# A change to a kernel

A Trainium2 kernel in Tile for eight cores. Each change is traced through the code before it is run; then its result is given, and at the end why.

## The inputs

From the reference program:

~~~python
D_MODEL = 1024
BATCH = 1
SEQ = 256
DEPTH = 2
POOL_WINDOWS = (2, 4, 8, 16)
N_POOL_GROUPS = 4
POOL_GROUP_DIM = 64
POOL_WIDTH = N_POOL_GROUPS * POOL_GROUP_DIM
DIFF_HEADS = 6
DIFF_HEAD_DIM = 64
DIFF_V_DIM = 2 * DIFF_HEAD_DIM
DIFF_QK = 2 * DIFF_HEADS * DIFF_HEAD_DIM
DIFF_WIDTH = DIFF_HEADS * DIFF_V_DIM
DIFF_QBLOCK = 128
CONV_CH = 256
CONV_WIDTH = 31
MOBA_HEADS = 6
MOBA_HEAD_DIM = 128
MOBA_WIDTH = MOBA_HEADS * MOBA_HEAD_DIM
MOBA_BLOCK = 256
MOBA_TOPK = 3
MOBA_QCHUNK = 16
MIX_WIDTH = POOL_WIDTH + DIFF_WIDTH
AB_IN = POOL_WIDTH + 2 * DIFF_QK + DIFF_WIDTH
CD_IN = 2 * CONV_CH + 3 * MOBA_WIDTH
D_FF = -(-8 * D_MODEL // (3 * 256)) * 256
N_AB = (DEPTH + 1) // 2
N_CD = DEPTH // 2
EPS = 1e-6
NEG = -1e30
kernel_name = "hybrid_pool_diffattn_conformer_moba_trunk"
_drawn_inputs = setup_float32
def setup_float32(seed: int = 0) -> dict:
    key = jax.random.key(0)
    ks = jax.random.split(key, 20)
    f32 = jnp.float32
    def nrm(k, shape, s):
        return jax.random.normal(k, shape, f32) * s
    return {
        "x": nrm(ks[0], (BATCH, SEQ, D_MODEL), 1.0),
        "norm_mix_g": 1.0 + nrm(ks[1], (DEPTH, D_MODEL), 0.02),
        "norm_ffn_g": 1.0 + nrm(ks[2], (DEPTH, D_MODEL), 0.02),
        "norm_final_g": 1.0 + nrm(ks[3], (D_MODEL,), 0.02),
        "ab_w_in": nrm(ks[4], (N_AB, D_MODEL, AB_IN), D_MODEL ** -0.5),
        "ab_w_out": nrm(ks[5], (N_AB, MIX_WIDTH, D_MODEL), MIX_WIDTH ** -0.5),
        "pool_w": nrm(ks[6], (N_AB, N_POOL_GROUPS, POOL_GROUP_DIM, POOL_GROUP_DIM), POOL_GROUP_DIM ** -0.5),
        "pool_scale": 1.0 + nrm(ks[7], (N_AB, POOL_WIDTH), 0.02),
        "diff_lambda": nrm(ks[8], (N_AB, 4, DIFF_HEAD_DIM), 0.1),
        "diff_subln_g": 1.0 + nrm(ks[9], (N_AB, DIFF_V_DIM), 0.02),
        "cd_w_in": nrm(ks[10], (N_CD, D_MODEL, CD_IN), D_MODEL ** -0.5),
        "cd_w_out": nrm(ks[11], (N_CD, MIX_WIDTH, D_MODEL), MIX_WIDTH ** -0.5),
        "conv_w": nrm(ks[12], (N_CD, CONV_WIDTH, CONV_CH), CONV_WIDTH ** -0.5),
        "conv_b": nrm(ks[13], (N_CD, CONV_CH), 0.02),
        "conv_ln_g": 1.0 + nrm(ks[14], (N_CD, CONV_CH), 0.02),
        "conv_ln_b": nrm(ks[15], (N_CD, CONV_CH), 0.02),
        "ffn_w_gate": nrm(ks[16], (DEPTH, D_MODEL, D_FF), D_MODEL ** -0.5),
        "ffn_w_up": nrm(ks[17], (DEPTH, D_MODEL, D_FF), D_MODEL ** -0.5),
        "ffn_w_down": nrm(ks[18], (DEPTH, D_FF, D_MODEL), D_FF ** -0.5),
    }
def setup_float32(seed=0):
    import zlib
    import numpy as np
    out = dict(_drawn_inputs(seed))
    spreads = {}
    factors = {'norm_ffn_g': 3.253,
     'norm_final_g': 3.013,
     'pool_scale': 7.182,
     'diff_subln_g': 3.933,
     'conv_b': 5.781,
     'conv_ln_g': 8.0,
     'conv_ln_b': 8.0}
    for name, (base, spread) in spreads.items():
        noise = np.random.default_rng([zlib.crc32(name.encode()), seed]).standard_normal(out[name].shape)
        drawn = base * np.exp(spread * noise) if base else spread * noise
        out[name] = __import__('jax').numpy.asarray(drawn.astype(out[name].dtype))
    for name, factor in factors.items():
        out[name] = (out[name] * factor).astype(out[name].dtype)
    return out
def setup_inputs():
    return {k: jnp.asarray(v).astype(jnp.bfloat16) for k, v in setup_float32(0).items()}
~~~

## The kernel

This version passes the check below.

~~~python
import heapq
import numpy as np
import ml_dtypes
import concourse.bass as bass
from concourse import mybir
AF = mybir.ActivationFunctionType
ALU = mybir.AluOpType
AX = mybir.AxisListType
BF = mybir.dt.bfloat16
F32 = mybir.dt.float32
ALL = ("core_a", "core_b", "hbm")
EPS = 1e-6
WINDOWS = (2, 4, 8, 16)
def input_shard_spec():
    return {
        "ab_w_out": (None, None, ALL),
        "cd_w_out": (None, None, ALL),
        "ffn_w_gate": (None, None, ALL),
        "ffn_w_up": (None, None, ALL),
        "ffn_w_down": (None, ALL, None),
    }
def _bf(a):
    return np.ascontiguousarray(a.astype(ml_dtypes.bfloat16))
def _consts():
    i = np.arange(128)
    ident = np.eye(128, dtype=np.float32)
    mask = np.where(i[None, :] <= i[:, None], 0.0, -1e30).astype(np.float32)
    c1 = _bf(np.concatenate([ident, mask], axis=1))
    bands = []
    s, t = i[:, None], i[None, :]
    for w in WINDOWS:
        inside = ((t - s) >= 0) & ((t - s) < w)
        first = np.where(inside, 1.0 / np.minimum(t + 1, w), 0.0) - ident
        own = np.where(inside, 1.0 / w, 0.0) - ident
        prev = np.where((t + 128 - s) < w, 1.0 / w, 0.0)
        bands += [first, own, prev]
    cband = _bf(np.concatenate(bands, axis=1))
    wide = np.zeros((128, 15 * 128), np.float32)
    wide[:, 7 * 128:8 * 128] = ident
    sel = np.zeros((128, 8, 128), np.float32)
    for p in range(128):
        for c in range(8):
            sel[p, c, (p % 16) * 8 + c] = 1.0
    same = (i[:, None] // 8 == i[None, :] // 8).astype(np.float32)
    spread = (np.arange(8)[:, None] == (i[None, :] % 8)).astype(np.float32)
    return dict(c1=c1, cband=cband, wide=_bf(wide), sel=_bf(sel.reshape(128, 1024)),
                same=np.ascontiguousarray(same), spread=_bf(spread))
HOP, LAND, LATER = 0.13, 2.4, 0.15
LAM = 8.4
START = (3.5, 4.3)
WIN0, WIN0P = (6.5, 7.5), (9.0, 9.8)
DIAG = 10.5
AT = {"y0": (20.0, 22.8), "h0": (0, 0), "r0": (0, 0), "n0": (0, 0),
      "y1": (0, 0), "h1": (0, 0), "r1": (0, 0)}
def kernel(tc, ins, outs):
    nc = tc.nc
    groups = [list(range(8))]
    pid = nc.partition_id()
    cst = {k: nc.inline_tensor(v, name="cst_" + k) for k, v in _consts().items()}
    x = ins["x"][0]
    out = outs[0][0]
    from contextlib import ExitStack
    with ExitStack() as es:
        pool = es.enter_context(tc.sbuf_pool(name="sbuf", bufs=1))
        pa = es.enter_context(tc.psum_pool(name="pacc", bufs=2))
        p1 = es.enter_context(tc.psum_pool(name="pone", bufs=1))
        names = ["y0", "h0", "r0", "n0", "y1", "h1", "o"]
        land = {(n, X): pool.tile([128, 8, 128], BF, name=f"l_{n}_{X}") for n in names for X in (0, 1)}
        for X in (0, 1):
            land["r1", X] = pool.tile([128, 1024], BF, name=f"l_r1_{X}")
            for n in ("h0", "n0", "h1"):
                land[n + "s", X] = pool.tile([128, 8, 1], F32, name=f"l_{n}s_{X}")
        land["first", 0] = pool.tile([128, 8, 1], F32, name="l_first")
        xt = [pool.tile([128, 1024], BF, name=f"x{X}") for X in (0, 1)]
        c1 = pool.tile([128, 256], BF, name="c1")
        vr = pool.tile([8, 128], BF, name="vr")
        nc.sync.dma_start(out=xt[0][:], in_=x[0:128, :])
        nc.scalar.dma_start(out=vr[:], in_=ins["norm_mix_g"][0].rearrange("(k p) -> k p", p=128))
        nc.scalar.dma_start(out=c1[:], in_=cst["c1"][:, :])
        nc.sync.dma_start(out=xt[1][:], in_=x[128:256, :])
        keys = list(land)
        with tc.collective(replica_groups=groups, shared_outs=[land[k][:] for k in keys], sems=len(keys)) as cc:
            sem = dict(zip(keys, cc.sems))
            order = {mybir.EngineType.PE, mybir.EngineType.Activation, mybir.EngineType.DVE, mybir.EngineType.Pool,
                     mybir.EngineType.SP}
            def prog(role):
                with tc.manual_schedule(engines=order):
                    _role(nc, cc, sem, land, pool, pa, p1, ins, cst, xt, c1, vr, x, out, pid, role)
            with tc.If(pid >= 2) as a0:
                prog(2)
            with a0.Else():
                with tc.If(pid == 0) as a1:
                    prog(0)
                with a1.Else():
                    prog(1)
class _Clock:
    def __init__(self):
        self.now, self.last, self.free, self.sent = 0.0, None, {}, {}
        self.pe = self.fill = None
        self.share = 0.0
    def op(self, eng, dur):
        ready = self.now if eng == self.last else self.now + HOP
        gap = ready - self.free.get(eng, 0.0)
        if eng is self.pe and gap > 0.6 and self.fill:
            for _ in range(min(int(gap * self.share / 0.25), 8)):
                self.fill()
        self.now = max(ready, self.free.get(eng, 0.0)) + dur
        self.free[eng] = self.now
        self.last = eng
    def run(self, streams):
        heap = [(t, i, g) for i, (t, g) in enumerate(streams)]
        heapq.heapify(heap)
        while heap:
            t, i, g = heapq.heappop(heap)
            self.now, self.last = t - LATER * (i == 1), None
            try:
                d = next(g)
            except StopIteration:
                continue
            t = self.now
            if d is not None:
                t = max(t, self.sent.get(d, 0.0) + LAND, AT.get(d[0], (0, 0))[d[1]]) if len(d) == 2 else max(t, d[0])
            heapq.heappush(heap, (t + LATER * (i == 1), i, g))
class _Timed:
    def __init__(self, clock, eng, base, per):
        self.clock, self.eng, self.base, self.per = clock, eng, base, per
    def __getattr__(self, name):
        call = getattr(self.eng, name)
        def timed(out, *args, **kw):
            n = 1
            for d in out.shape[1:]:
                n *= d
            dur = self.base + self.per * n
            if kw.get("op") == ALU.pow:
                dur = 0.5
            if kw.get("accum_out") is not None:
                dur += 0.09
            self.clock.op(self.eng, dur)
            return call(out, *args, **kw)
        return timed
def _role(nc, cc, sem, land, pool, pa, p1, ins, cst, xt, c1, vr, x, out, pid, role):
    attn = role == 2
    ck = _Clock()
    PE = _Timed(ck, nc.tensor, 0.005, 0.00048)
    mm, T = PE.matmul, PE.transpose
    ck.pe = nc.tensor
    ck.share = 0.5 if attn else 0.0
    ck.free[nc.tensor] = 1.6 if attn else 8.7
    act = _Timed(ck, nc.scalar, 0.06, 0.00085).activation
    V = _Timed(ck, nc.vector, 0.065, 0.00115)
    G = _Timed(ck, nc.gpsimd, 0.05, 0.0024)
    nc.scalar.preload_act_table_set("exp_and_others")
    def sb(shape, dtype, name):
        return pool.tile(shape, dtype, name=name)
    def acc(X):
        return pa.tile([128, 512], F32, name=f"acc{X}")
    def tr(X):
        return pa.tile([128, 1024], BF, name=f"acc{X}")
    def st(X):
        return p1.tile([128, 512], F32, name=f"st{X}")
    idle = p1.tile([128, 512], F32, name="idle")
    ident, mask = c1[:, 0:128], c1[:, 128:256]
    def own(src):
        return src[:, bass.ds(pid * 128, 128)] if attn else src[:, role * 128:(role + 1) * 128]
    def ld(dst, src):
        nc.sync.dma_start(out=dst, in_=src)
    def rows(src, k0, k1):
        return src[k0 * 128:k1 * 128, :].rearrange("(k p) f -> p k f", p=128)
    w0, w1 = ins["ab_w_in"][0], ins["cd_w_in"][0]
    NW0 = 384 if attn else 128
    NW1 = 384 if attn else 512
    win = [sb([128, 8, NW0], BF, "win0"), sb([128, 8, NW1], BF, "win1")]
    def load_win(l, k0, k1, js=(0, 1, 2)):
        w = (w0, w1)[l]
        if not attn:
            ld(win[l][:, k0:k1, :], rows(w[:, role * 128:(role + 1) * 128] if l == 0 else w[:, 0:512], k0, k1))
            return
        base = (256, 512)[l]
        for j in js:
            ld(win[l][:, k0:k1, j * 128:(j + 1) * 128], rows(w[:, bass.ds(pid * 128 + (base + j * 768 - 256), 128)], k0, k1))
    wo = [sb([128, 8, 128], BF, f"wo{l}") for l in (0, 1)]
    wg = [sb([128, 8, 352], BF, f"wg{l}") for l in (0, 1)]
    wu = [sb([128, 8, 352], BF, f"wu{l}") for l in (0, 1)]
    wd = [sb([128, 3, 1024], BF, f"wd{l}") for l in (0, 1)]
    def load_wo(l):
        for k in (0, 4):
            ld(wo[l][:, k:k + 4, :], rows(ins[("ab_w_out", "cd_w_out")[l]][0], k, k + 4))
    def load_gu(t, name, l, k0, k1, step):
        for k in range(k0, k1, step):
            ld(t[l][:, k:k + step, :], rows(ins[name][l], k, k + step))
    def load_wd(l):
        d = ins["ffn_w_down"][l]
        ld(wd[l][:, 0, :], d[0:128, :])
        ld(wd[l][:, 1, :], d[128:256, :])
        ld(wd[l][0:96, 2, :], d[256:352, :])
    NV = 4 if attn else 74
    if attn:
        load_win(0, 0, 4, (0, 1))
        load_win(0, 4, 8, (0, 1))
        load_win(0, 0, 8, (2,))
    else:
        load_win(0, 0, 4)
        load_win(0, 4, 8)
    vr2 = sb([NV, 128], BF, "vr2")
    if attn:
        lam_r = sb([128, 256], BF, "lam_r")
        ld(lam_r[:], ins["diff_lambda"][0].flatten().partition_broadcast(128))
    else:
        bands = sb([128, 2, 3, 128], BF, "bands")
        ld(bands[:], cst["cband"][:, role * 768:(role + 1) * 768].rearrange("p (g k t) -> p g k t", g=2, k=3))
        pw = sb([128, 128], BF, "pw")
        G.memset(pw[:], 0.0)
        for g in (0, 1):
            ld(pw[g * 64:(g + 1) * 64, g * 64:(g + 1) * 64], ins["pool_w"][0, 2 * role + g])
        for r0, n in ((4, "pool_scale"), (6, "conv_b"), (8, "conv_ln_g"), (10, "conv_ln_b")):
            ld(vr2[r0:r0 + 2, :], ins[n][:, :].rearrange("a (k p) -> (a k) p", p=128))
        ld(vr2[12:74, :], ins["conv_w"][0].rearrange("a (k p) -> (a k) p", p=128))
    ld(vr2[0:1, :], own(ins["norm_ffn_g"][0:1, :]))
    ld(vr2[1:2, :], own(ins["norm_mix_g"][1:2, :]))
    ld(vr2[2:3, :], own(ins["norm_ffn_g"][1:2, :]))
    ld(vr2[3:4, :], ins["diff_subln_g"][:, :])
    xc = sb([128, 2, 128], BF, "xc")
    ld(xc[:], (x[:, bass.ds(pid * 128, 128)] if attn else x[:, role * 128:(role + 1) * 128]).rearrange("(k p) f -> p k f", p=128))
    load_wo(0)
    load_gu(wg, "ffn_w_gate", 0, 0, 8, 4)
    load_gu(wu, "ffn_w_up", 0, 0, 8, 4)
    load_wd(0)
    er = sb([128, 1024], BF, "er")
    sel = sb([128, 8, 128], BF, "sel")
    same = sb([128, 128], F32, "same")
    spread = sb([8, 128], BF, "spread")
    g8 = sb([8, 128], BF, "g8")
    ld(spread[:], cst["spread"][:, :])
    ld(g8[:], ins["norm_final_g"][:].rearrange("(c f) -> c f", f=128))
    gates = []
    def gate(t):
        g = sb([1, 8], t.dtype, f"gate{len(gates)}")
        gates.append(g)
        ld(g[:], t[0:1, 0:8])
    def load_parts():
        for k in range(0, 8, 4):
            for j in range(3) if attn else (0,):
                load_win(1, k, k + 4, (j,))
                yield
        for t, n in ((wo, "cd_w_out"), (wg, "ffn_w_gate"), (wu, "ffn_w_up")):
            for k in range(0, 8, 4):
                ld(t[1][:, k:k + 4, :], rows(ins[n][1 if n[0] == "f" else 0], k, k + 4))
                yield
        d = ins["ffn_w_down"][1]
        for k in (0, 1):
            ld(wd[1][:, k, :], d[k * 128:(k + 1) * 128, :])
            yield
        ld(wd[1][0:96, 2, :], d[256:352, :])
        yield
        wide = cst["wide"]
        ld(er[:], wide[:, bass.ds(896 - pid * 128, 1024)] if attn else wide[:, 896 - role * 128:1920 - role * 128])
        yield
        ld(same[:], cst["same"][:, :])
        ld(sel[:], cst["sel"][:, :].rearrange("p (c m) -> p c m", c=8))
        yield
    parts = load_parts()
    def loads(t, n):
        gate(t)
        for _ in range(n):
            next(parts, None)
    ones = sb([128, 128], BF, "ones")
    V.memset(ones[:], 1.0)
    mhalf = sb([128, 1], F32, "mhalf")
    V.memset(mhalf[:], -0.5)
    identf = sb([128, 128], F32, "identf")
    vec = sb([128, 8], F32, "vec")
    vec2 = sb([128, NV], F32, "vec2")
    gf = sb([128, 128], F32, "gf")
    h = [sb([128, 128], F32, f"h{X}") for X in (0, 1)]
    if attn:
        qz = [sb([128, 2, 128], BF, f"qz{X}") for X in (0, 1)]
        for X in (0, 1):
            V.memset(qz[X][:], 0.0)
        gsub = sb([128, 1], F32, "gsub")
        nlam = sb([128, 1], F32, "nlam")
    else:
        diag = sb([128, 62, 128], BF, "diag")
        wh = sb([128, 62], BF, "wh")
        centre = sb([128, 2, 128], BF, "centre")
        onesf = sb([128, 128], F32, "onesf")
        lnh = sb([128, 4], F32, "lnh")
        V.memset(onesf[:], 1.0)
        V.memset(centre[:, 1, :], -1.0 / 256)
    def send(key, src, **pat):
        ck.sent[key] = ck.now
        inc = cc.remote_dma_broadcast_einops(land[key][:], src, remote_sem=sem[key], **pat)
        cc.wait_inc(sem[key], inc, acquire=[land[key][:]])
    def gather(n, X, src):
        send((n, X), src, repeat="R p f -> S p R f")
    frow = sb([128, 512], BF, "frow")
    G.memset(frow[:], 1.0)
    def fill():
        nc.tensor.matmul(idle[:], ones[:], frow[:], start=True, stop=True)
    ck.fill = fill
    gather("first", 0, mhalf[:, 0:1])
    def powh(m, tag):
        yield
        r = sb([128, 1], F32, tag)
        G.tensor_tensor(r[:], m, mhalf[:], op=ALU.pow)
        yield
        return r
    def setup():
        vp = tr(0)
        T(vp[:, 0:8], vr[:], ident[0:8, 0:8])
        V.tensor_copy(vec[:], vp[:, 0:8])
        V.tensor_copy(identf[:], ident)
        if attn:
            yield (LAM,)
            lp = sb([128, 2, 64], F32, "lp")
            lr = lam_r[:].rearrange("p (a b c) -> p a b c", a=2, b=2)
            V.tensor_tensor(lp[:], lr[:, :, 0, :], lr[:, :, 1, :], op=ALU.mult)
            ls = sb([128, 2], F32, "ls")
            V.tensor_reduce(ls[:], lp[:], axis=AX.X, op=ALU.add)
            le = sb([128, 2], F32, "le")
            act(le[:], ls[:], AF.Exp)
            V.scalar_tensor_tensor(nlam[:], le[:, 1:2], -0.2, le[:, 0:1], op0=ALU.add, op1=ALU.subtract)
    def setup2(X):
        vp = tr(X)
        T(vp[:, 0:NV], vr2[:], ident[0:NV, 0:NV])
        V.tensor_copy(vec2[:], vp[:, 0:NV])
        yield
        for i in (0, 1):
            xcp = tr(X)
            T(xcp[:, 0:128], xc[:, i, :], ident)
            act(h[i][:], xcp[:, 0:128], AF.Copy)
        if attn:
            V.tensor_scalar(gsub[:], vec2[:, 3:4], 0.8, None, op0=ALU.mult)
            return
        V.tensor_scalar(wh[:], vec2[:, 12:74], 0.5, None, op0=ALU.mult)
        V.tensor_scalar(centre[:, 0, :], ident, -1.0 / 256, None, op0=ALU.add)
        V.tensor_scalar(lnh[:], vec2[:, 8:12], 0.5, None, op0=ALU.mult)
    ready = []
    def diags():
        while not ready:
            yield (ck.now + 0.5,)
        def some(eng, j, n):
            eng.tensor_tensor(diag[:, j:j + n, :], ident.unsqueeze(1).to_broadcast([128, n, 128]),
                              wh[:, j:j + n].unsqueeze(2).to_broadcast([128, n, 128]), op=ALU.mult)
        for i in range(13):
            t = ck.now
            some(G, 36 + 2 * i, 2)
            if i < 12:
                ck.now = t
                some(V, 3 * i, 3)
            yield
    def gains():
        gp = acc(1)
        mm(gp[:, 0:128], spread[:], g8[:], start=True, stop=True)
        act(gf[:], gp[:, 0:128], AF.Copy)
        yield
    kT, vS, qTs = [None, None], [None, None], [None, None]
    xT, uS = [None, None], [None, None]
    hb = {}
    first = ((64, 0), (0, 64))
    def publish(n, X, p, col, last=False):
        hg = sb([128, 128], BF, f"hg_{n}{X}")
        V.tensor_scalar(hg[:], p, vec2[:, col:col + 1], None, op0=ALU.mult)
        gather(n, X, hg[:])
        yield
        sq = sb([128, 128], BF, f"sq_{n}{X}")
        act(sq[:], p, AF.Square)
        yield
        ss = acc(X)
        mm(ss[:, 0:1], sq[:], ones[:, 0:1], start=True, stop=True)
        yield
        s1 = sb([128, 1], F32, f"ss_{n}{X}")
        V.tensor_copy(s1[:], ss[:, 0:1])
        gather(n + "s", X, s1[:])
        yield
        if last:
            hb[X] = sb([128, 128], BF, f"hb{X}")
            act(hb[X][:], p, AF.Copy)
        else:
            V.tensor_copy(h[X][:], p)
    def half_rstd(n, X):
        yield n + "s", X
        j = sb([128, 8], F32, f"rj_{n}{X}")
        m = sb([128, 1], F32, f"rm_{n}{X}")
        V.tensor_scalar(j[:], land[n + "s", X][:].rearrange("p r b -> p (r b)"), 4.0 / 1024, 4.0 * EPS,
                        op0=ALU.mult, op1=ALU.add, accum_out=m[:])
        return (yield from powh(m[:], f"rr_{n}{X}"))
    def l0_pre(X):
        sq = sb([128, 1024], BF, f"xsq{X}")
        ss = sb([128, 1], F32, f"xss{X}")
        if X == 0:
            act(sq[:], xt[X][:], AF.Square, accum_out=ss[:])
        ta, tb = tr(X), tr(X)
        for k in range(8):
            t, i = (ta, k) if k < 5 else (tb, k - 5)
            T(t[:, i * 128:(i + 1) * 128], xt[X][:, k * 128:(k + 1) * 128], ident)
        o = xT[X] = sb([128, 8, 128], BF, f"xT{X}")
        V.tensor_tensor(o[:, 0:5, :], ta[:, 0:640].rearrange("p (k t) -> p k t", k=5),
                        vec[:, 0:5].unsqueeze(2).to_broadcast([128, 5, 128]), op=ALU.mult)
        for k in range(5, 8):
            act(o[:, k, :], tb[:, (k - 5) * 128:(k - 4) * 128], AF.Copy, scale=vec[:, k:k + 1])
        if X == 1:
            act(sq[:], xt[X][:], AF.Square, accum_out=ss[:])
        m = sb([128, 1], F32, f"xm{X}")
        V.tensor_scalar(m[:], ss[:], 1.0 / 1024, EPS, op0=ALU.mult, op1=ALU.add)
        return (yield from powh(m[:], f"xr{X}"))
    def qkv(X, src, l, rstd, qscale, kscale):
        w = win[l]
        p, pv = acc(X), acc(X)
        for k in range(8):
            mm(p[:, 0:256], src[:, k, :], w[:, k, 0:256], start=(k == 0), stop=(k == 7))
            if k % 4 == 3:
                yield
        for k in range(8):
            mm(pv[:, 0:128], src[:, k, :], w[:, k, 256:384], start=(k == 0), stop=(k == 7))
        yield
        r = rstd if l == 0 else (yield from rstd)
        qk = sb([128, 256], BF, f"qk{l}{X}")
        V.tensor_scalar(qk[:], p[:, 0:256], r[:], kscale, op0=ALU.mult, op1=ALU.mult)
        yield
        v = vS[X] = sb([128, 128], BF, f"v{l}{X}")
        if kscale == 1.0:
            act(v[:], pv[:, 0:128], AF.Copy, scale=r[:])
        else:
            V.tensor_scalar(v[:], pv[:, 0:128], r[:], kscale, op0=ALU.mult, op1=ALU.mult)
        tk = tr(X)
        T(tk[:, 0:128], qk[:, 128:256], ident)
        tq = tr(X)
        T(tq[:, 0:128], qk[:, 0:128], ident)
        yield
        kT[X] = sb([128, 128], BF, f"kT{l}{X}")
        V.tensor_copy(kT[X][:], tk[:, 0:128])
        ck.now -= 0.2
        if l == 1:
            qT = sb([128, 128], BF, f"qT{l}{X}")
            act(qT[:], tq[:, 0:128], AF.Copy, scale=qscale)
            qTs[X] = [qT[:]]
        else:
            for u in (0, 1):
                rs = slice(u * 64, (u + 1) * 64)
                act(qz[X][rs, u, :], tq[rs, 0:128], AF.Copy, scale=qscale)
            qTs[X] = [qz[X][:, u, :] for u in (0, 1)]
        yield
    def probs(X, subs, res):
        nk = 128 * (X + 1)
        ss = [acc(X) for _ in range(subs)]
        for u in range(subs):
            for kt in range(X + 1):
                o = ss[u][:, kt * 128:(kt + 1) * 128]
                if kt == X:
                    mm(o, ident, mask, start=True, stop=False)
                mm(o, qTs[X][u], kT[kt][:], start=(kt != X), stop=True)
        yield
        nm = sb([128, subs], F32, f"nm{subs}{X}")
        for u in reversed(range(subs)):
            V.tensor_reduce(nm[:, u:u + 1], ss[u][:, 0:nk], axis=AX.X, op=ALU.max, negate=True)
            yield
        for u in reversed(range(subs)):
            P = sb([128, nk], BF, f"P{subs}{u}{X}")
            sm = sb([128, 1], F32, f"sm{subs}{u}{X}")
            act(P[:], ss[u][:, 0:nk], AF.Exp, bias=nm[:, u:u + 1], accum_out=sm[:])
            res[:0] = [(P, sm)]
            yield
    def transposed(a, X, tag):
        n = X + 1
        t = tr(X)
        for j in range(n):
            T(t[:, j * 128:(j + 1) * 128], a[:, j * 128:(j + 1) * 128], ident)
        yield
        o = sb([128, n, 128], BF, tag)
        V.tensor_copy(o[:].rearrange("p a b -> p (a b)"), t[:, 0:n * 128])
        yield
        return o
    def l0_attn(X):
        t0 = ck.now
        r = yield from l0_pre(X)
        ck.now = t0
        yield (WIN0[X],)
        yield from qkv(X, xT[X], 0, r, 0.125, 1.0)
        if X == 1:
            yield from setup2(X)
        res = []
        yield from probs(X, 2, res)
        (P0, s0), (P1, s1) = res
        nk = 128 * (X + 1)
        ri = sb([128, 1], F32, f"ri{X}")
        V.reciprocal(ri[:], s1[:])
        c = sb([128, 1], F32, f"cc{X}")
        V.scalar_tensor_tensor(c[:], ri[:], nlam[:], s0[:], op0=ALU.mult, op1=ALU.mult)
        a = sb([128, nk], BF, f"a{X}")
        V.scalar_tensor_tensor(a[:], P1[:], c[:], P0[:], op0=ALU.mult, op1=ALU.add)
        e0 = sb([128, 1], F32, f"e0{X}")
        V.scalar_tensor_tensor(e0[:], s0[:], EPS, s0[:], op0=ALU.mult, op1=ALU.mult)
        yield
        aT = yield from transposed(a, X, f"aT0{X}")
        o = st(X)
        for kt in range(X + 1):
            mm(o[:, 0:128], aT[:, kt, :], vS[kt][:], start=(kt == 0), stop=(kt == X))
        yield
        sq = sb([128, 128], BF, f"osq{X}")
        ss = sb([128, 1], F32, f"oss{X}")
        act(sq[:], o[:, 0:128], AF.Square, accum_out=ss[:])
        yield
        m = sb([128, 1], F32, f"om{X}")
        V.tensor_scalar(m[:], ss[:], 1.0 / 128, e0[:], op0=ALU.mult, op1=ALU.add)
        rr = yield from powh(m[:], f"orr{X}")
        yield
        y = sb([128, 128], BF, f"y{X}")
        V.tensor_scalar(y[:], o[:, 0:128], rr[:], None, op0=ALU.mult)
        yield
        t = tr(X)
        T(t[:, 0:128], y[:], ident)
        yield
        yT = sb([128, 128], BF, f"yT0{X}")
        V.tensor_scalar(yT[:], t[:, 0:128], gsub[:], None, op0=ALU.mult)
        gather("y0", X, yT[:])
        yield
        loads(yT, (3, 2)[X])
    def l0_pool(X):
        t0 = ck.now
        r = yield from l0_pre(X)
        ck.now = t0
        if X == 0:
            yield from setup2(X)
            ready.append(True)
        yield (WIN0P[X],)
        p = acc(X)
        for k in range(8):
            mm(p[:, 0:128], xT[X][:, k, :], win[0][:, k, :], start=(k == 0), stop=(k == 7))
        yield
        u = uS[X] = sb([128, 128], BF, f"u{X}")
        V.tensor_scalar(u[:], p[:, 0:128], r[:], None, op0=ALU.mult)
        yield
        dT = st(X)
        for g in (0, 1):
            cols = slice(g * 64, (g + 1) * 64)
            if X == 0:
                mm(dT[cols, 0:128], uS[0][:, cols], bands[:, g, 0, :], start=True, stop=True)
            else:
                mm(dT[cols, 0:128], uS[0][:, cols], bands[:, g, 2, :], start=True, stop=False)
                mm(dT[cols, 0:128], uS[1][:, cols], bands[:, g, 1, :], start=False, stop=True)
        yield
        d = sb([128, 128], BF, f"dT{X}")
        V.tensor_copy(d[:], dT[:, 0:128])
        yield
        yp = acc(X)
        mm(yp[:, 0:128], pw[:], d[:], start=True, stop=True)
        yield
        yT = sb([128, 128], BF, f"yT0{X}")
        V.tensor_scalar(yT[:], yp[:, 0:128], vec2[:, 4 + role:5 + role], None, op0=ALU.mult)
        gather("y0", X, yT[:])
        ck.share = 0.6
    def out_proj(X, l):
        p = st(X)
        mm(p[:, 0:128], identf[:], h[X][:], start=True, stop=False)
        yield f"y{l}", X
        Y = land[f"y{l}", X]
        for k in range(8):
            if l == 1 and X == 0 and k < 2:
                for i in (0, 1):
                    o = first[i][0]
                    mm(p[:, o:o + 64], wo[l][:, k, :], Y[:, i, k * 64:(k + 1) * 64], start=False, stop=False)
                continue
            if l == 1 and k < 2:
                rhs = Y[:, 0:2, k * 64:(k + 1) * 64]
                o = p[:, 0:128].rearrange("p (a b) -> p a b", a=2)
            else:
                rhs, o = Y[:, k, :], p[:, 0:128]
            mm(o, wo[l][:, k, :], rhs, start=False, stop=(k == 7))
        yield
        yield from publish(f"h{l}", X, p[:, 0:128], 0 if l == 0 else 2, last=(l == 1))
    def ffn(X, l):
        yield f"h{l}", X
        n = f"h{l}"
        H = land[n, X]
        g, u = acc(X), acc(X)
        for k in range(8):
            mm(g[:, 0:352], H[:, k, :], wg[l][:, k, :], start=(k == 0), stop=(k == 7))
            if k % 4 == 3:
                yield
        for k in range(4):
            mm(u[:, 0:352], H[:, k, :], wu[l][:, k, :], start=(k == 0), stop=False)
        yield
        for k in range(4, 8):
            mm(u[:, 0:352], H[:, k, :], wu[l][:, k, :], start=False, stop=(k == 7))
        yield
        ck.now -= 1.4
        rh = yield from half_rstd(n, X)
        r2 = sb([128, 1], F32, f"r2{l}{X}")
        V.scalar_tensor_tensor(r2[:], rh[:], 2.0, rh[:], op0=ALU.mult, op1=ALU.mult)
        yield
        th = sb([128, 352], BF, f"th{l}{X}")
        act(th[:], g[:, 0:352], AF.Tanh, scale=rh[:])
        yield
        w = sb([128, 352], BF, f"fw{l}{X}")
        V.scalar_tensor_tensor(w[:], th[:], 1.0, g[:, 0:352], op0=ALU.add, op1=ALU.mult)
        yield
        a = sb([128, 352], BF, f"fa{l}{X}")
        V.scalar_tensor_tensor(a[:], w[:], r2[:], u[:, 0:352], op0=ALU.mult, op1=ALU.mult)
        yield
        t, t2 = tr(X), tr(X)
        for j in (0, 1):
            T(t[:, j * 128:(j + 1) * 128], a[:, j * 128:(j + 1) * 128], ident)
        T(t2[0:96, 0:128], a[:, 256:352], ident)
        yield
        aT = sb([128, 3, 128], BF, f"faT{l}{X}")
        V.tensor_copy(aT[:, 0:2, :].rearrange("p a b -> p (a b)"), t[:, 0:256])
        ck.now -= 0.3
        act(aT[0:96, 2, :], t2[0:96, 0:128], AF.Copy)
        yield
        kk = [128, 128, 96]
        part = sb([128, 8, 128], BF, f"part{l}{X}")
        pf = part[:].rearrange("p a b -> p (a b)")
        ps = [acc(X), acc(X)]
        for half in (0, 1):
            p = ps[half]
            c = slice(half * 512, half * 512 + 512)
            if l == 0:
                for dt in range(4):
                    cd = (half * 4 + dt) * 128
                    for j in range(3):
                        mm(p[:, dt * 128:(dt + 1) * 128], wd[l][0:kk[j], j, cd:cd + 128], aT[0:kk[j], j, :],
                           start=(j == 0), stop=(j == 2))
            else:
                mm(p[:], hb[X][:], er[:, c], start=True, stop=False)
                for j in range(3):
                    mm(p[:], aT[0:kk[j], j, :], wd[l][0:kk[j], j, c], start=False, stop=(j == 2))
            yield
            if half == 0:
                t1 = ck.now
                act(pf[:, 0:512], ps[0][:], AF.Copy)
                yield
                ck.now = t1
        act(pf[:, 512:1024], ps[1][:], AF.Copy)
        if l == 0:
            send(("r0", X), part[:], rearrange="R p S f -> S p R f")
        else:
            send(("r1", X), pf, rearrange="R (S t) f -> S (R t) f")
    def reduce0(X):
        p = st(X)
        mm(p[:, 0:128], identf[:], h[X][:], start=True, stop=False)
        yield "r0", X
        R = land["r0", X]
        for k in range(8):
            mm(p[:, 0:128], ident, R[:, k, :], start=False, stop=(k == 7))
        yield
        yield from publish("n0", X, p[:, 0:128], 1)
    def l1_attn(X):
        yield "n0", X
        yield from qkv(X, land["n0", X], 1, half_rstd("n0", X), 128 ** -0.5, 2.0)
        res = []
        yield from probs(X, 1, res)
        ((P, sm),) = res
        ri = sb([128, 1], F32, f"ri1{X}")
        V.reciprocal(ri[:], sm[:])
        a = sb([128, 128 * (X + 1)], BF, f"a1{X}")
        V.tensor_scalar(a[:], P[:], ri[:], None, op0=ALU.mult)
        yield
        aT = yield from transposed(a, X, f"aT1{X}")
        o = st(X)
        for kt in range(X + 1):
            mm(o[:, 0:128], vS[kt][:], aT[:, kt, :], start=(kt == 0), stop=(kt == X))
        yield
        yT = sb([128, 128], BF, f"yT1{X}")
        V.tensor_copy(yT[:], o[:, 0:128])
        gather("y1", X, yT[:])
    cv = []
    def l1_conv(X):
        yield "n0", X
        t0 = X * 128 + first[role][X]
        lo = t0 if (role, X) == (0, 1) else max(t0 - 30, 0)
        n = t0 + 64 - lo
        H = land["n0", X]
        ls = slice(lo - X * 128, lo - X * 128 + n)
        pr = [acc(X), acc(X)]
        w = win[1]
        for c in (2, 3, 0, 1):
            for k in range(8):
                mm(pr[c // 2][:, (c % 2) * n:(c % 2 + 1) * n], w[:, k, c * 128:(c + 1) * 128], H[:, k, ls],
                   start=(k == 0), stop=(k == 7))
        yield
        ck.now -= 1.0
        r = yield from half_rstd("n0", X)
        dr = sb([128, n], F32, f"cdr{X}")
        V.tensor_scalar(dr[:], ident[:, ls], r[:], 2.0, op0=ALU.mult, op1=ALU.mult)
        yield
        rp = st(X)
        mm(rp[:, 0:n], onesf[:], dr[:], start=True, stop=True)
        yield
        Rt = sb([128, n], F32, f"cR{X}")
        act(Rt[:], rp[:, 0:n], AF.Copy)
        yield
        Rb = Rt[:].unsqueeze(1).to_broadcast([128, 2, n])
        uv, bv = [p[:, 0:2 * n].rearrange("p (c t) -> p c t", c=2) for p in pr]
        br = sb([128, 2, n], F32, f"cbr{X}")
        V.tensor_tensor(br[:], bv, Rb, op=ALU.mult)
        yield
        e = sb([128, 2, n], F32, f"ce{X}")
        act(e[:], br[:], AF.Tanh, scale=0.5)
        yield
        ck.now -= 0.3
        ur = sb([128, 2, n], F32, f"cur{X}")
        V.tensor_tensor(ur[:], uv, Rb, op=ALU.mult)
        yield
        if role == 0:
            if X == 0:
                cv.append(sb([128, 2, 158], BF, "chg"))
            hg, at, base = cv[0], lo - 34, t0 - 30 - 34
        else:
            hg, at, base = sb([128, 2, 94], BF, f"chg{X}"), 94 - n, 0
            if X == 0:
                V.memset(hg[:, :, 0:30], 0.0)
        V.scalar_tensor_tensor(hg[:, :, at:at + n], e[:], 1.0, ur[:], op0=ALU.add, op1=ALU.mult)
        yield
        cp = [acc(X), acc(X)]
        for c in (0, 1):
            for j in range(31):
                mm(cp[c][:, 0:64], diag[:, 2 * j + c, :], hg[:, c, base + j:base + j + 64], start=(j == 0), stop=(j == 30))
        yield
        cb = sb([128, 2, 64], BF, f"cb{X}")
        act(cb[:, 0, :], cp[0][:, 0:64], AF.Identity, bias=vec2[:, 6:7])
        yield
        V.tensor_scalar(cb[:, 1, :], cp[1][:, 0:64], vec2[:, 7:8], None, op0=ALU.add)
        yield
        dp = acc(X)
        for c in (0, 1):
            for c2 in (c, 1 - c):
                mm(dp[:, c * 64:(c + 1) * 64], centre[:, 0 if c2 == c else 1, :], cb[:, c2, :], start=(c2 == c), stop=(c2 != c))
        yield
        dq = sb([128, 2, 64], BF, f"cdq{X}")
        act(dq[:].rearrange("p a b -> p (a b)"), dp[:, 0:128], AF.Square)
        yield
        va = st(X)
        for c in (0, 1):
            mm(va[0:64, 0:1], dq[:, c, :], ones[:, 0:1], start=(c == 0), stop=(c == 1))
        yield
        vm = sb([64, 1], F32, f"cvm{X}")
        V.tensor_scalar(vm[:], va[0:64, 0:1], 1.0 / 256, EPS, op0=ALU.mult, op1=ALU.add)
        yield
        rs = sb([64, 1], F32, f"crs{X}")
        G.tensor_tensor(rs[:], vm[:], mhalf[0:64, :], op=ALU.pow)
        yield
        ds = sb([64, 64], F32, f"cds{X}")
        V.tensor_scalar(ds[:], identf[0:64, 0:64], rs[:], None, op0=ALU.mult)
        yield
        rb = st(X)
        mm(rb[:, 0:64], onesf[0:64, :], ds[:], start=True, stop=True)
        yield
        rbs = sb([128, 64], F32, f"crbs{X}")
        act(rbs[:], rb[:, 0:64], AF.Copy)
        yield
        z = sb([128, 2, 64], F32, f"cz{X}")
        V.tensor_tensor(z[:], dp[:, 0:128].rearrange("p (c t) -> p c t", c=2), rbs[:].unsqueeze(1).to_broadcast([128, 2, 64]), op=ALU.mult)
        yield
        tz = sb([128, 2, 64], F32, f"ctz{X}")
        zh = sb([128, 2, 64], F32, f"czh{X}")
        for c in (0, 1):
            V.tensor_scalar(zh[:, c, :], z[:, c, :], lnh[:, c:c + 1], lnh[:, 2 + c:3 + c], op0=ALU.mult, op1=ALU.add)
            yield
            act(tz[:, c, :], zh[:, c, :], AF.Tanh)
            if c == 0:
                ck.now -= 0.2
            yield
        yT = sb([128, 128], BF, f"yT1{X}")
        fl = lambda t: t[:].rearrange("p a b -> p (a b)")
        V.scalar_tensor_tensor(yT[:], fl(tz), 1.0, fl(zh), op0=ALU.add, op1=ALU.mult)
        gather("y1", X, yT[:])
    def final(X):
        yield "r1", X
        R = land["r1", X]
        p = st(X)
        for c in range(8):
            mm(p[:, 0:128], sel[:, c, :], R[:, c * 128:(c + 1) * 128], start=(c == 0), stop=(c == 7))
        yield
        sq = sb([128, 128], F32, f"zsq{X}")
        ss = sb([128, 1], F32, f"zss{X}")
        act(sq[:], p[:, 0:128], AF.Square, accum_out=ss[:])
        yield
        tot = acc(X)
        mm(tot[:, 0:1], same[:], ss[:], start=True, stop=True)
        yield
        m = sb([128, 1], F32, f"zm{X}")
        V.tensor_scalar(m[:], tot[:, 0:1], 1.0 / 1024, EPS, op0=ALU.mult, op1=ALU.add)
        r = yield from powh(m[:], f"zr{X}")
        yield
        o = sb([128, 128], BF, f"o{X}")
        V.scalar_tensor_tensor(o[:], p[:, 0:128], r[:], gf[:], op0=ALU.mult, op1=ALU.mult)
        gather("o", X, o[:])
        if role == 0:
            ld(out[X * 128:(X + 1) * 128, :].flatten().rearrange("(R p f) -> p R f", R=8, p=128), land["o", X][:])
    def stream(X):
        yield from (l0_attn if attn else l0_pool)(X)
        yield from out_proj(X, 0)
        if X == 1:
            loads(h[1], 5 if attn else 4)
            yield from gains()
        yield from ffn(X, 0)
        yield from reduce0(X)
        if X == 1:
            loads(h[1], 8)
        yield from (l1_attn if attn else l1_conv)(X)
        yield from out_proj(X, 1)
        if X == 1:
            loads(hb[1], 9)
        yield from ffn(X, 1)
        yield from final(X)
    streams = [(START[0], stream(0)), (START[1], stream(1)), (0.0, setup())]
    if not attn:
        streams.append((DIAG, diags()))
    ck.run(streams)
    import sys as _s; print("SENT", role, {f"{a}{b}": round(t+9,1) for (a,b),t in ck.sent.items()}, file=_s.stderr, flush=True)
~~~

## The check

Each version is built for the chip and then run in the instruction-level simulator with its race detector on. The run must end, and the outputs must be finite and agree with the reference within bounds. A version can fail by a data race, a semaphore race, a deadlock, NaN or inf, wrong values, a read of memory that it has not written, or a refusal by the build. The simulator fills memory that was never written with NaN and refuses most reads of bytes that still belong to an earlier tile. Tile gives a tile its slot at its first write; tiles of one tag take their slots in the order in which the code first writes them, while other ready work may be reordered; a deadlock over slots is found when the kernel is built. The race detector takes semaphore waits and drains, with what follows from them, as order. Queue order serves between TensorE's matmuls and transposes, except in the row-tile case below; on another engine it does not order a compute instruction's write after an earlier compute instruction's read, whatever the distance. It also counts as data races, when nothing orders them, two engines on one PSUM bank and 32-partition quadrant, reads included; two matmuls from different row tiles of one tiling mode into one bank and quadrant; and two Pool instructions in which different Q7 cores both read or both write the same 16 partitions, the cores being counted from each operand's start partition. A wait on an engine's compute instruction covers its earlier compute instructions. Most reads of SBUF or PSUM bytes last written under another tensor's name are refused, padding included.

## Change 1, to the kernel above

~~~diff
--- before.py
+++ after.py
@@ -35,23 +35,20 @@
         prev = np.where((t + 128 - s) < w, 1.0 / w, 0.0)
         bands += [first, own, prev]
     cband = _bf(np.concatenate(bands, axis=1))
-    wide = np.zeros((128, 15 * 128), np.float32)
-    wide[:, 7 * 128:8 * 128] = ident
-    sel = np.zeros((128, 8, 128), np.float32)
-    for p in range(128):
-        for c in range(8):
-            sel[p, c, (p % 16) * 8 + c] = 1.0
-    same = (i[:, None] // 8 == i[None, :] // 8).astype(np.float32)
-    spread = (np.arange(8)[:, None] == (i[None, :] % 8)).astype(np.float32)
-    return dict(c1=c1, cband=cband, wide=_bf(wide), sel=_bf(sel.reshape(128, 1024)),
+    p, m = np.arange(128)[:, None], np.arange(64)[None, :]
+    tok = (p % 16) == (m // 4)
+    sel = [tok & (m % 4 == c) for c in range(4)] + [tok & (p // 16 == 2 * (m % 4) + e) for e in (0, 1)]
+    j = np.arange(64)
+    same = (j[:, None] // 4 == j[None, :] // 4).astype(np.float32)
+    spread = (np.arange(4)[:, None] == (j[None, :] % 4)).astype(np.float32)
+    return dict(c1=c1, cband=cband, sel=_bf(np.concatenate(sel, axis=1).astype(np.float32)),
                 same=np.ascontiguousarray(same), spread=_bf(spread))
-HOP, LAND, LATER = 0.13, 2.4, 0.15
+HOP, LAND, LATER = 0.13, 2.0, 0.6
 LAM = 8.4
 START = (3.5, 4.3)
 WIN0, WIN0P = (6.5, 7.5), (9.0, 9.8)
 DIAG = 10.5
-AT = {"y0": (20.0, 22.8), "h0": (0, 0), "r0": (0, 0), "n0": (0, 0),
-      "y1": (0, 0), "h1": (0, 0), "r1": (0, 0)}
+AT = {"y0": (19.0, 22.5), "y1": (51.0, 56.5)}
 def kernel(tc, ins, outs):
     nc = tc.nc
     groups = [list(range(8))]
@@ -64,9 +61,11 @@
         pool = es.enter_context(tc.sbuf_pool(name="sbuf", bufs=1))
         pa = es.enter_context(tc.psum_pool(name="pacc", bufs=2))
         p1 = es.enter_context(tc.psum_pool(name="pone", bufs=1))
-        names = ["y0", "h0", "r0", "n0", "y1", "h1", "o"]
+        names = ["y0", "h0", "r0", "n0", "y1", "h1"]
         land = {(n, X): pool.tile([128, 8, 128], BF, name=f"l_{n}_{X}") for n in names for X in (0, 1)}
         for X in (0, 1):
+            land["o", X] = pool.tile([64, 8, 256], BF, name=f"l_o_{X}")
+            land["e", X] = pool.tile([128, 128], BF, name=f"l_e_{X}")
             land["r1", X] = pool.tile([128, 1024], BF, name=f"l_r1_{X}")
             for n in ("h0", "n0", "h1"):
                 land[n + "s", X] = pool.tile([128, 8, 1], F32, name=f"l_{n}s_{X}")
@@ -144,7 +143,6 @@
     PE = _Timed(ck, nc.tensor, 0.005, 0.00048)
     mm, T = PE.matmul, PE.transpose
     ck.pe = nc.tensor
-    ck.share = 0.5 if attn else 0.0
     ck.free[nc.tensor] = 1.6 if attn else 8.7
     act = _Timed(ck, nc.scalar, 0.06, 0.00085).activation
     V = _Timed(ck, nc.vector, 0.065, 0.00115)
@@ -225,13 +223,12 @@
     load_gu(wg, "ffn_w_gate", 0, 0, 8, 4)
     load_gu(wu, "ffn_w_up", 0, 0, 8, 4)
     load_wd(0)
-    er = sb([128, 1024], BF, "er")
-    sel = sb([128, 8, 128], BF, "sel")
-    same = sb([128, 128], F32, "same")
-    spread = sb([8, 128], BF, "spread")
-    g8 = sb([8, 128], BF, "g8")
+    sel = sb([128, 6, 64], BF, "sel")
+    same = sb([64, 64], F32, "same")
+    spread = sb([4, 64], BF, "spread")
+    g4 = sb([4, 256], BF, "g4")
     ld(spread[:], cst["spread"][:, :])
-    ld(g8[:], ins["norm_final_g"][:].rearrange("(c f) -> c f", f=128))
+    ld(g4[:], ins["norm_final_g"][:].rearrange("(c f) -> c f", f=256))
     gates = []
     def gate(t):
         g = sb([1, 8], t.dtype, f"gate{len(gates)}")
@@ -252,11 +249,8 @@
             yield
         ld(wd[1][0:96, 2, :], d[256:352, :])
         yield
-        wide = cst["wide"]
-        ld(er[:], wide[:, bass.ds(896 - pid * 128, 1024)] if attn else wide[:, 896 - role * 128:1920 - role * 128])
-        yield
         ld(same[:], cst["same"][:, :])
-        ld(sel[:], cst["sel"][:, :].rearrange("p (c m) -> p c m", c=8))
+        ld(sel[:], cst["sel"][:, :].rearrange("p (c m) -> p c m", c=6))
         yield
     parts = load_parts()
     def loads(t, n):
@@ -264,13 +258,15 @@
         for _ in range(n):
             next(parts, None)
     ones = sb([128, 128], BF, "ones")
+    frow = sb([128, 512], BF, "frow")
     V.memset(ones[:], 1.0)
+    V.memset(frow[:], 1.0)
     mhalf = sb([128, 1], F32, "mhalf")
     V.memset(mhalf[:], -0.5)
     identf = sb([128, 128], F32, "identf")
     vec = sb([128, 8], F32, "vec")
     vec2 = sb([128, NV], F32, "vec2")
-    gf = sb([128, 128], F32, "gf")
+    gf = sb([64, 256], F32, "gf")
     h = [sb([128, 128], F32, f"h{X}") for X in (0, 1)]
     if attn:
         qz = [sb([128, 2, 128], BF, f"qz{X}") for X in (0, 1)]
@@ -292,8 +288,6 @@
         cc.wait_inc(sem[key], inc, acquire=[land[key][:]])
     def gather(n, X, src):
         send((n, X), src, repeat="R p f -> S p R f")
-    frow = sb([128, 512], BF, "frow")
-    G.memset(frow[:], 1.0)
     def fill():
         nc.tensor.matmul(idle[:], ones[:], frow[:], start=True, stop=True)
     ck.fill = fill
@@ -305,6 +299,9 @@
         yield
         return r
     def setup():
+        if attn:
+            for _ in range(5):
+                fill()
         vp = tr(0)
         T(vp[:, 0:8], vr[:], ident[0:8, 0:8])
         V.tensor_copy(vec[:], vp[:, 0:8])
@@ -350,12 +347,11 @@
             yield
     def gains():
         gp = acc(1)
-        mm(gp[:, 0:128], spread[:], g8[:], start=True, stop=True)
-        act(gf[:], gp[:, 0:128], AF.Copy)
+        mm(gp[0:64, 0:256], spread[:], g4[:], start=True, stop=True)
+        act(gf[:], gp[0:64, 0:256], AF.Copy)
         yield
     kT, vS, qTs = [None, None], [None, None], [None, None]
     xT, uS = [None, None], [None, None]
-    hb = {}
     first = ((64, 0), (0, 64))
     def publish(n, X, p, col, last=False):
         hg = sb([128, 128], BF, f"hg_{n}{X}")
@@ -373,8 +369,15 @@
         gather(n + "s", X, s1[:])
         yield
         if last:
-            hb[X] = sb([128, 128], BF, f"hb{X}")
-            act(hb[X][:], p, AF.Copy)
+            hb = sb([128, 128], BF, f"hb{X}")
+            act(hb[:], p, AF.Copy)
+            yield
+            t = tr(X)
+            T(t[:, 0:128], hb[:], ident)
+            yield
+            hT = h[X] = sb([128, 128], BF, f"hT{X}")
+            act(hT[:], t[:, 0:128], AF.Copy)
+            send(("e", X), hT[:], rearrange="R (S t) f -> S (R t) f")
         else:
             V.tensor_copy(h[X][:], p)
     def half_rstd(n, X):
@@ -475,6 +478,10 @@
         r = yield from l0_pre(X)
         ck.now = t0
         yield (WIN0[X],)
+        if X == 0:
+            fill()
+            fill()
+            ck.share = 0.5
         yield from qkv(X, xT[X], 0, r, 0.125, 1.0)
         if X == 1:
             yield from setup2(X)
@@ -577,25 +584,31 @@
             mm(g[:, 0:352], H[:, k, :], wg[l][:, k, :], start=(k == 0), stop=(k == 7))
             if k % 4 == 3:
                 yield
-        for k in range(4):
-            mm(u[:, 0:352], H[:, k, :], wu[l][:, k, :], start=(k == 0), stop=False)
-        yield
-        for k in range(4, 8):
-            mm(u[:, 0:352], H[:, k, :], wu[l][:, k, :], start=False, stop=(k == 7))
-        yield
-        ck.now -= 1.4
+        t1, ck.now = ck.now, 0.0
         rh = yield from half_rstd(n, X)
         r2 = sb([128, 1], F32, f"r2{l}{X}")
         V.scalar_tensor_tensor(r2[:], rh[:], 2.0, rh[:], op0=ALU.mult, op1=ALU.mult)
+        t2, ck.now = ck.now, t1
+        for k in range(8):
+            mm(u[:, 0:352], H[:, k, :], wu[l][:, k, :], start=(k == 0), stop=(k == 7))
+            if k % 4 == 3:
+                yield
+        t3, ck.now = ck.now, max(t1, t2)
         yield
         th = sb([128, 352], BF, f"th{l}{X}")
         act(th[:], g[:, 0:352], AF.Tanh, scale=rh[:])
         yield
+        t4, ck.now = ck.now, max(ck.now, t3)
+        us = sb([128, 352], BF, f"us{l}{X}")
+        act(us[:], u[:, 0:352], AF.Copy, scale=r2[:])
+        t5, ck.now = ck.now, t4
+        yield
         w = sb([128, 352], BF, f"fw{l}{X}")
         V.scalar_tensor_tensor(w[:], th[:], 1.0, g[:, 0:352], op0=ALU.add, op1=ALU.mult)
+        ck.now = max(ck.now, t5)
         yield
         a = sb([128, 352], BF, f"fa{l}{X}")
-        V.scalar_tensor_tensor(a[:], w[:], r2[:], u[:, 0:352], op0=ALU.mult, op1=ALU.mult)
+        V.tensor_tensor(a[:], w[:], us[:], op=ALU.mult)
         yield
         t, t2 = tr(X), tr(X)
         for j in (0, 1):
@@ -621,9 +634,8 @@
                         mm(p[:, dt * 128:(dt + 1) * 128], wd[l][0:kk[j], j, cd:cd + 128], aT[0:kk[j], j, :],
                            start=(j == 0), stop=(j == 2))
             else:
-                mm(p[:], hb[X][:], er[:, c], start=True, stop=False)
                 for j in range(3):
-                    mm(p[:], aT[0:kk[j], j, :], wd[l][0:kk[j], j, c], start=False, stop=(j == 2))
+                    mm(p[:], aT[0:kk[j], j, :], wd[l][0:kk[j], j, c], start=(j == 0), stop=(j == 2))
             yield
             if half == 0:
                 t1 = ck.now
@@ -768,25 +780,29 @@
         yield "r1", X
         R = land["r1", X]
         p = st(X)
-        for c in range(8):
-            mm(p[:, 0:128], sel[:, c, :], R[:, c * 128:(c + 1) * 128], start=(c == 0), stop=(c == 7))
-        yield
-        sq = sb([128, 128], F32, f"zsq{X}")
-        ss = sb([128, 1], F32, f"zss{X}")
-        act(sq[:], p[:, 0:128], AF.Square, accum_out=ss[:])
+        for e in (0, 1):
+            mm(p[0:64, e * 128:(e + 1) * 128], sel[:, 4 + e, :], land["e", X][:], start=True, stop=False)
+        for c in range(4):
+            mm(p[0:64, 0:256], sel[:, c, :], R[:, c * 256:(c + 1) * 256], start=False, stop=(c == 3))
+        yield
+        sq = sb([64, 256], F32, f"zsq{X}")
+        ss = sb([64, 1], F32, f"zss{X}")
+        act(sq[:], p[0:64, 0:256], AF.Square, accum_out=ss[:])
         yield
         tot = acc(X)
-        mm(tot[:, 0:1], same[:], ss[:], start=True, stop=True)
-        yield
-        m = sb([128, 1], F32, f"zm{X}")
-        V.tensor_scalar(m[:], tot[:, 0:1], 1.0 / 1024, EPS, op0=ALU.mult, op1=ALU.add)
-        r = yield from powh(m[:], f"zr{X}")
-        yield
-        o = sb([128, 128], BF, f"o{X}")
-        V.scalar_tensor_tensor(o[:], p[:, 0:128], r[:], gf[:], op0=ALU.mult, op1=ALU.mult)
+        mm(tot[0:64, 0:1], same[:], ss[:], start=True, stop=True)
+        yield
+        m = sb([64, 1], F32, f"zm{X}")
+        V.tensor_scalar(m[:], tot[0:64, 0:1], 1.0 / 1024, EPS, op0=ALU.mult, op1=ALU.add)
+        yield
+        r = sb([64, 1], F32, f"zr{X}")
+        G.tensor_tensor(r[:], m[:], mhalf[0:64, :], op=ALU.pow)
+        yield
+        o = sb([64, 256], BF, f"o{X}")
+        V.scalar_tensor_tensor(o[:], p[0:64, 0:256], r[:], gf[:], op0=ALU.mult, op1=ALU.mult)
         gather("o", X, o[:])
         if role == 0:
-            ld(out[X * 128:(X + 1) * 128, :].flatten().rearrange("(R p f) -> p R f", R=8, p=128), land["o", X][:])
+            ld(out[X * 128:(X + 1) * 128, :].flatten().rearrange("(R p f) -> p R f", R=8, p=64), land["o", X][:])
     def stream(X):
         yield from (l0_attn if attn else l0_pool)(X)
         yield from out_proj(X, 0)
@@ -800,7 +816,7 @@
         yield from (l1_attn if attn else l1_conv)(X)
         yield from out_proj(X, 1)
         if X == 1:
-            loads(hb[1], 9)
+            loads(h[1], 9)
         yield from ffn(X, 1)
         yield from final(X)
     streams = [(START[0], stream(0)), (START[1], stream(1)), (0.0, setup())]
~~~

### Trace

1. The hunks in order.
- `_consts`: drops `wide`; `sel` becomes six [128,64] blocks, `same` [64,64], `spread` [4,64].
- Clock constants: `LAND` 2.0, `LATER` 0.6, `AT` only for `y0` and `y1`.
- Landing tiles: `("o",X)` becomes [64,8,256], `("e",X)` [128,128] is new, with one more semaphore per key.
- `_role`: `ck.share` no longer set at the start; `er` dropped; `sel`, `same`, `spread`, `g4` in new shapes; one part fewer in `load_parts`.
- `frow` is set by VectorE, earlier; five fills in `setup` and two in `l0_attn`.
- `gains`: [64,256] in bank `acc1`.
- `publish(last=True)`: transpose in tag `acc{X}`, `hT{X}`, a send on `e`.
- `ffn`: the statistics move ahead of the `u` matmuls; new `us`; the residual matmul on `er` leaves layer 1.
- `final`: 64 output partitions, two residual matmuls and four sum matmuls in `st{X}`; the output rearrange uses p=64.
- `stream`: `loads(h[1], 9)`.

2. Constants. With p=37, R = 37//16 = 2 and t = 5. Block c has a one where p%16 == m//4 and m%4 == c, so row m is token m//4, feature chunk m%4 of 256. Block 4+e needs p//16 == 2*(m%4)+e: rank 2 goes to chunk 1, e=0, that is features 256 to 383, which is 2*128. The concatenation is 6*64 = 384 columns, and the load is split with c=6. Do `spread` and `g4` agree? Row c of `g4` holds features 256c on; `spread[c,m]` is one where m%4 == c. Operands [4,64] and [4,256] give [64,256]. That agrees.

3. Semaphores and landing keys. There are 12 name tiles, 2 `o`, 2 `e`, 2 `r1`, 6 statistics and `first`: 25 keys, with `sems=len(keys)`. Each key is sent once per role: `e` in `publish(last=True)`, reached only from `out_proj(X, 1)`. The send is followed by `cc.wait_inc(sem[key], inc, acquire=[land[key][:]])`, so the read in `final` of `land["e", X]` is of an acquired tile. `final` waits in the model only on `r1`; `e` is sent earlier in the same generator, so its acquire comes before the read in program order.

4. Content of `e`. `out_proj` leaves p as [feature, token]; `hb` copies it, and the transpose gives [token, feature] in bf16 from bf16, into a bf16 tile of 1024 columns, one bank. "R (S t) f -> S (R t) f" puts token t of rank R on partition 16R+t, 128 columns wide. That is the layout step 2 assumed. `h[X]` becomes `hT`; later readers of `h[X]` are only `loads(h[1], 9)`, since `out_proj(X,1)` has already used the float32 tile. The gate tile takes `t.dtype`, bf16, so it matches.

5. Load counts. An attention role has 6+6+3+1 = 16 parts; loads take 3, 2, 5, 8, 9, so the last part (`same`, `sel`) comes within the 8 at `reduce0(1)`. Other roles have 2+6+3+1 = 12 parts; loads of 4 then 8 reach exactly 12. Does `final(0)` come after that point? Stream 0 cannot pass `y1` before 51.0, while stream 1's `reduce0` follows its 22.5 wait by modelled work that ends well before 51.0. `sel` is written before it is read.

6. `fill` before its operands? `ones` and `frow` are memset by VectorE in the straight code before `ck.run`; `setup` calls `fill` inside it. The five matmuls write `idle`, its own bank, never read. PSUM holds two slots of `acc0`, two of `acc1`, and `st0`, `st1`, `idle`: seven banks of eight.

7. `ffn` slots. `g` and `u` take both slots of `acc{X}`. Between `u`'s allocation and `t, t2 = tr(X), tr(X)`, `half_rstd` takes no PSUM. `g` is read by `th` and `w`, `u` by `us`; all three come before `a`, and `t` and `t2` come after it. The slots free before they are needed. `us` is a ScalarE Copy with a [128,1] scale, r2 = 2*rh*rh, and `a` = w*us, the same product as before with one more bf16 rounding. VectorE's `tensor_tensor` now reads two SBUF operands that both start at partition 0. `ck.now = 0.0` affects only the modelled order: the next resume is at `sent + LAND`.

8. Could that order make a cycle across cores? The `h0s` wait of a role follows its own send of `h0s` for the same X. One such cycle would be a role that waits on `y1`(1) before it sends `h1`(0); the model holds stream 1 at 56.5 and stream 0 only at 51.0, and a late conv 0 delays conv 1 on the same engines as well. No such inversion shows in the printed lines.

9. `final`, layer-1 residual. The old code put the residual in with one full-bank `start=True` matmul for each half in `ffn`. Now, in `st{X}`:
`mm(p[0:64, e * 128:(e + 1) * 128], sel[:, 4 + e, :], land["e", X][:], start=True, stop=False)`
for e=0 and e=1, then `mm(p[0:64, 0:256], sel[:, c, :], ..., start=False, stop=(c == 3))` for c = 0..3. All write one 2 KiB bank, partitions 0 to 63, quadrants 0 and 1. Does the second start harm the first group? The Trainium skill's page on PSUM says a first matmul clears the written bits of the whole bank on the quadrants it touches, whatever columns it writes, and that a later matmul without the flag overwrites where the bit is clear.

10. By hand. e=0: bits cleared, columns 0–127 written, their bits set. e=1: bits of columns 0–511 cleared in quadrants 0 and 1, columns 128–255 written, only their bits set; columns 0–127 keep data with bits clear. c=0, columns 0–255, no start: columns 128–255 add; columns 0–127 overwrite, and the e=0 residual is gone. c=1, c=2, c=3: all bits set, they add. The result in columns 0–127 is the sum of the eight FFN partials without the residual; in columns 128–255 it is complete.

11. Does some other line cover it? TensorE keeps matmul order, so the c=0 matmul cannot fall between the two starts. Groups elsewhere finish before the next start in their bank: `probs` closes kt=0 before the mask start for kt=1; `dp` finishes c=0 before c=1; the layer-0 half of `ffn` finishes each dt. In `l0_pool` the two g groups sit on different quadrants. None of them leaves a group open across a start as `final` does.

12. The rest of `final`. `same` [64,64] with `ss` [64,1] gives the sum over the four chunks of a token. The pow on GpSimd uses SBUF operands `m` and `mhalf[0:64, :]`, both from partition 0. The output offset R*16384 + p*256 + f with p = 4t + chunk is token 16R+t, feature 256*chunk + f. The shapes are right. The values are finite, since the lost term is only replaced.

13. Size of the error. The missing term is the whole residual stream x plus the earlier layers, for 128 of every 256 features, that is half of all output features, for both X. The mean square is wrong as well, so the other half is scaled wrongly. That is far beyond rounding.

14. Weighing. Slots, semaphores, loads and layouts close on their lines. The second `start=True` in an open bank is met on every schedule, so the forecast is a run that ends with finite, wrong outputs. The remaining doubt is a refusal of the second start in an open bank, which no line shows.

Verdict before the run: it gives wrong values (chance of passing: 8 in 100).

### Result

The version read memory that it had not written, or went out of bounds.

~~~text
concourse.bass_interp.WorkerFailure: Worker process crashed during simulation: 3 (exit code 1), 4 (exit code 1), 5 (exit code 1), 6 (exit code 1), 7 (exit code 1)
Worker 3 raised RuntimeError: Attempt to read data for sbuf tensor h0_200 (id: 59) accessed memory that's uninitialized
(The other workers' errors are in this exception's `raised`, and on stderr.)
~~~

## Trying a fix

Worker 3 read `h0_200`, the tile `h[0]`, before it was written; workers 3 to 7, which run the attention arm, crashed. In that arm `h[0]`, `vec2` and `gsub` are written only by `setup2(1)`, behind `qkv(1)`, while stream 0 needs `gsub` for `yT` and `h[0]` at the first matmul of `out_proj(0, 0)`, before its `y0` wait. Only the modelled clock orders the streams. `LATER = 0.6` keys stream 1 later at each step; recounted roughly, stream 0 emits that matmul near 16.9 and `setup2(1)` resumes near 17.4. A read emitted first has no writer to wait for. The repair tried orders the writes inside stream 0: moving only the matmul would leave `gsub`. Steps 9 and 10 also hold: the second open `start=True` in `final` loses a residual, so one covering start is needed.

~~~diff
--- before.py
+++ after.py
@@ -484,5 +484,5 @@
             ck.share = 0.5
         yield from qkv(X, xT[X], 0, r, 0.125, 1.0)
-        if X == 1:
+        if X == 0:
             yield from setup2(X)
         res = []
@@ -781,8 +781,9 @@
         R = land["r1", X]
         p = st(X)
-        for e in (0, 1):
-            mm(p[0:64, e * 128:(e + 1) * 128], sel[:, 4 + e, :], land["e", X][:], start=True, stop=False)
         for c in range(4):
-            mm(p[0:64, 0:256], sel[:, c, :], R[:, c * 256:(c + 1) * 256], start=False, stop=(c == 3))
+            mm(p[0:64, 0:256], sel[:, c, :], R[:, c * 256:(c + 1) * 256], start=(c == 0), stop=(c == 3))
+            if c == 0:
+                for e in (0, 1):
+                    mm(p[0:64, e * 128:(e + 1) * 128], sel[:, 4 + e, :], land["e", X][:], start=False, stop=False)
         yield
         sq = sb([64, 256], F32, f"zsq{X}")
~~~

Stream 0 now emits `setup2(0)` between its projections and scores, so `h[0]` and `gsub` precede their readers whatever the clock says; stream 1 needs them much later. The three transposes take `acc0` slots whose readers are already emitted. In `final` one start covers all 256 columns and everything else adds. The remaining risk is a shifted modelled order elsewhere, or a fault in the new `e` exchange or the cross-core order that the crash hid. Chance of passing: 80 in 100.

The patched version passed the check.

The run confirms the patched version in the simulator; it was not run on a chip. The move cures the fault: generator order puts stream 0's reads after the writes. "written only by `setup2(1)`" is false for `h[0]`: `V.tensor_copy(h[X][:], p)` in `publish` writes it too, though later. Stream 1's reads of `h[1]` and `gsub` still rest on the clock. Neither hunk was tested alone.

## Why change 1 failed

The rule comes from the code and the message: a dependence on a write exists only if that write is emitted before the read. No generator edge joined the two streams; in the kernel before the change, `LATER` at 0.15 kept stream 1's key close enough for `setup2(1)` to be emitted first, and that alone protected the lines. The fault is not one of the simulator alone: the emitted program itself reads before writing.

The second fault has its own rule, from the Trainium skill's PSUM page: a start clears the written bits of the whole bank on the quadrants it touches, so a second start there, while a group is still open, makes that group's next matmul overwrite its sum. Groups in different quadrants do not disturb each other, and groups on disjoint columns may share a bank and quadrant if only the first matmul issued there has the start. So the try's "one covering start is needed" is too strict: with the start on the `e = 0` matmul alone, the `e = 1` matmul would meet clear bits and overwrite, and the sums would then add to both. Before the change the residual had its own full-bank start in `ffn`, and `final` had one start over all its columns.

The trace in hindsight. Step 2 opens with "Constants" but never takes up `LATER`, and step 7 dismisses the edit `ck.now = 0.0` because it affects "only the modelled order". That order is the order of emission, so it decides whether a read has a write before it. No step asked who writes `h[0]` before `out_proj(0, 0)`; step 4 looked only at later readers of `h`. The printed `if X == 1:` call beside stream 0's matmul shows the cross-stream dependence, and the printed durations allow the heap to be replayed.

Steps 9 to 13 found a second fault that stands by the Trainium skill's PSUM page. The run stopped before it could show, and no run tested it alone. The patched version lacks it: one start at `c == 0` covers columns 0 to 255, and the residuals add. Step 14 forecast a run that ends with wrong values, but the `h[0]` read is also fixed at emission and comes far earlier.

To carry over. When a clock model chooses emission order among generators, treat a changed constant such as `LATER` as a reordering, and for each tile written in one stream and read in another check that the write is still emitted first.
